# A change to a kernel

A Trainium2 kernel in raw Bass. Each change is traced through the code before it is run; then its result is given, and at the end why.

## The inputs

From the reference program:

~~~python
D_MODEL = 1024
BATCH = 1
SEQ = 1024
DEPTH = 1
DSA_HEADS = D_MODEL // 128
DSA_HEAD_DIM = 64
DSA_LATENT = D_MODEL // 8
IDX_HEADS = 4
IDX_DIM = 32
TOPK_MAX = 256
DIFF_HEADS = D_MODEL // 256
DIFF_QK_DIM = 64
DIFF_V_DIM = 2 * DIFF_QK_DIM
DSA_OUT = DSA_HEADS * DSA_HEAD_DIM
DIFF_OUT = DIFF_HEADS * DIFF_V_DIM
MIX_WIDTH = DSA_OUT + DIFF_OUT
IN_SPLITS = (DSA_HEADS * DSA_HEAD_DIM,
             DSA_LATENT,
             IDX_HEADS * IDX_DIM,
             IDX_DIM,
             IDX_HEADS,
             DIFF_HEADS * 2 * DIFF_QK_DIM,
             DIFF_HEADS * 2 * DIFF_QK_DIM,
             DIFF_HEADS * DIFF_V_DIM)
IN_WIDTH = sum(IN_SPLITS)
Q_BLOCK = 128
N_GROUPS = 4
EXPERTS_PER_GROUP = 8
N_EXPERTS = N_GROUPS * EXPERTS_PER_GROUP
EXPERT_TOPK = 2
D_EXPERT = D_MODEL // 4
EPS = 1e-6
kernel_name = "hybrid_dsa_diffattn_hmoe_block"
_drawn_inputs = setup_inputs
def setup_inputs(seed: int = 0) -> dict:
    key = jax.random.key(seed)
    ks = jax.random.split(key, 26)
    f32 = jnp.float32
    D = D_MODEL
    def nrm(k, shape, std):
        return jax.random.normal(k, shape, f32) * std
    def gain(k, shape):
        return 1.0 + 0.05 * jax.random.normal(k, shape, f32)
    return {
        "x": nrm(ks[0], (BATCH, SEQ, D), 1.0),
        "c": nrm(ks[1], (BATCH, D), 1.0),
        "w_ada": nrm(ks[2], (DEPTH, D, 6 * D), 0.5 * D ** -0.5),
        "b_ada": nrm(ks[3], (DEPTH, 6 * D), 0.02),
        "g_attn": gain(ks[4], (DEPTH, D)),
        "w_in": nrm(ks[5], (DEPTH, D, IN_WIDTH), D ** -0.5),
        "g_kv": gain(ks[6], (DEPTH, DSA_LATENT)),
        "w_uk": nrm(ks[7], (DEPTH, DSA_HEADS, DSA_LATENT, DSA_HEAD_DIM), DSA_LATENT ** -0.5),
        "w_uv": nrm(ks[8], (DEPTH, DSA_HEADS, DSA_LATENT, DSA_HEAD_DIM), DSA_LATENT ** -0.5),
        "lam_q1": nrm(ks[9], (DEPTH, DIFF_QK_DIM), 0.1),
        "lam_k1": nrm(ks[10], (DEPTH, DIFF_QK_DIM), 0.1),
        "lam_q2": nrm(ks[11], (DEPTH, DIFF_QK_DIM), 0.1),
        "lam_k2": nrm(ks[12], (DEPTH, DIFF_QK_DIM), 0.1),
        "g_sub": gain(ks[13], (DEPTH, DIFF_V_DIM)),
        "w_out": nrm(ks[14], (DEPTH, MIX_WIDTH, D), MIX_WIDTH ** -0.5),
        "g_moe": gain(ks[15], (DEPTH, D)),
        "w_group": nrm(ks[16], (DEPTH, D, N_GROUPS), D ** -0.5),
        "b_group": nrm(ks[17], (DEPTH, N_GROUPS), 0.01),
        "w_router": nrm(ks[18], (DEPTH, D, N_EXPERTS), D ** -0.5),
        "b_router": nrm(ks[19], (DEPTH, N_EXPERTS), 0.01),
        "w_gate": nrm(ks[20], (DEPTH, N_EXPERTS, D, D_EXPERT), D ** -0.5),
        "w_up": nrm(ks[21], (DEPTH, N_EXPERTS, D, D_EXPERT), D ** -0.5),
        "w_down": nrm(ks[22], (DEPTH, N_EXPERTS, D_EXPERT, D), D_EXPERT ** -0.5),
        "g_final": gain(ks[23], (D,)),
    }
def setup_inputs(seed=0):
    import zlib
    import numpy as np
    out = dict(_drawn_inputs(seed))
    spreads = {}
    factors = {'g_kv': 7.386,
     'lam_q1': 8.0,
     'lam_k1': 8.0,
     'lam_k2': 43.744,
     'g_sub': 5.134,
     'g_moe': 3.457,
     'b_group': 8.0,
     'b_router': 8.0,
     'lam_q2': 8.0}
    for name, (base, spread) in spreads.items():
        noise = np.random.default_rng([zlib.crc32(name.encode()), seed]).standard_normal(out[name].shape)
        drawn = base * np.exp(spread * noise) if base else spread * noise
        out[name] = __import__('jax').numpy.asarray(drawn.astype(out[name].dtype))
    for name, factor in factors.items():
        out[name] = (out[name] * factor).astype(out[name].dtype)
    return out
~~~

## The kernel

This version passes the check below. Parts that the changes do not touch are left out, as marked.

~~~python
import math
from contextlib import ExitStack
import concourse.bass as bass
from concourse import mybir
F32 = mybir.dt.float32
I32 = mybir.dt.int32
U32 = mybir.dt.uint32
ALU = mybir.AluOpType
ACT = mybir.ActivationFunctionType
AX_X = mybir.AxisListType.X
P = 128
BANK = 512
# ... lines 13 to 18 left out
def hybrid_layer(nc, x, c, w_ada, b_ada, g_attn, w_in, g_kv, w_uk, w_uv, lam_q1, lam_k1, lam_q2, lam_k2,
                 g_sub, w_out, g_moe, w_group, b_group, w_router, b_router, w_gate, w_up, w_down, g_final, out):
    _, S, D = x.shape
    T = S // P
    KC = D // P
    _, NH, LAT, DH = w_uk.shape
    DV = g_sub.shape[1]
    QD = lam_q1.shape[1]
    NG = w_group.shape[2]
    NE = w_router.shape[2]
    EPG = NE // NG
    NR = NG + NE
    DE = w_gate.shape[3]
    IH = 4
    ID = 32
    OFF_LAT = NH * DH
    OFF_FQ = OFF_LAT + LAT + IH * ID + ID + IH
# ... lines 36 to 38 left out
    TOPK = min(256, S // 4)
    T0 = TOPK // P
    EPS = 1e-6
    LAM0 = 0.8 - 0.6 * math.exp(0.0)
    NEG = -1e30
    LOW = -3.0e38
    NOV = 2 * S // P
    NT = NE + NOV
    MODC = 2 * KC
    NROW = 6 * D // BANK - 4
# ... lines 49 to 55 left out
    assert D == 1024 and S == 1024 and DH == 64 and QD == 64 and DV == 128 and LAT == 128
    assert NH == 2 * UNITS and NDIFF == UNITS and DE == 256 and NE == 32 and NG == 4 and T0 == 2
# ... lines 58 to 63 left out
    NS = len(sel_tiles)
    h2_dram = nc.dram_tensor("h2_rows", [S, D], F32, kind="Internal").ap()
    mod_dram = nc.dram_tensor("modulation_row", [1, NROW * BANK], F32, kind="Internal").ap()
    y_dram = nc.dram_tensor("expert_rows", [NT * P, D], F32, kind="Internal").ap()
    ctx = ExitStack()
    with ctx:
        def sb(name, shape, dt=F32):
            return ctx.enter_context(nc.sbuf_tensor(name, shape, dt))
        def sem(name):
            return ctx.enter_context(nc.semaphore(name))
# ... lines 74 to 86 left out
        HT = sb("HT", [P, KC, S])
        QKV = sb("QKV", [P, 6 * 4096])
        X = sb("X", [P, 8192])
        SC = sb("SC", [P, SCW])
        BIAS = sb("BIAS", [P, 3, S])
        R = sb("R", [P, S])
        ident = sb("ident", [P, P])
        ones = sb("ones", [P, P])
        before = sb("before", [P, P])
# ... lines 96 to 101 left out
        cact = sb("cact", [P, KC])
# ... lines 103 to 107 left out
        gsub = sb("gsub", [P, DV])
        lam2 = sb("lam2", [P, 4])
        wuk = sb("wuk", [P, NH, DH])
        wuv = sb("wuv", [P, NH, DH])
        wgr = sb("wgr", [P, KC, NR])
        bgr = sb("bgr", [P, NR])
        iw = sb("iw", [P, T, IH])
        tk = sb("tk", [P, 6, NS], U32)
        cnt = sb("cnt", [P, 2, NS])
# ... lines 117 to 122 left out
        logits = sb("logits", [P, T, NR])
        rt = sb("rt", [P, 14, T])
        lst = sb("lst", [P, NT], I32)
        slot = sb("slot", [P, 2, T], I32)
        idx = sb("idx", [P, 2], I32)
        ovi = sb("ovi", [P, NOV + 2], I32)
        PS = ctx.enter_context(nc.psum_tensor("PS", [P, 8, BANK], F32))
        vrows = BIAS[0:MODC + 2 * KC, 0, 0:P]
        lamv = BIAS[:, 1, 0:4 * QD].rearrange("p (a n) -> p a n", a=4)
        ada = [QKV[:, 4096 * i:4096 * (i + 1)].rearrange("p (j n) -> p j n", j=KC) for i in range(4)]
        WI = QKV[:, 4 * 4096:4 * 4096 + KC * NIDX].rearrange("p (j n) -> p j n", j=KC)
        brow = QKV[0:1, 18720:18720 + 2 * BANK].rearrange("p (a n) -> p a n", a=2)
        mrow = QKV[0:1, 22560:22560 + 2 * BANK].rearrange("p (a n) -> p a n", a=2)
# ... lines 136 to 142 stand in the diff
        zero_rows = X[:, 7 * S:8 * S]
        k_at = {"dsa": 0, "diff": 4 * 4096}
        q_at = {"dsa": 2 * 4096, "diff": 3 * 4096}
        vd = QKV[:, 4096:2 * 4096].rearrange("p (t n) -> p t n", t=T)
        vf = QKV[:, 5 * 4096:6 * 4096]
        HF = HT[:, :, :].rearrange("p k n -> p (k n)")
        more = {"diff": HF[:, 0:4 * S], "dsa": QKV[:, 5 * 4096:6 * 4096]}
        sc_buf = {kind: [X[:, 0:2 * S], X[:, 2 * S:4 * S], m[:, 0:2 * S]] for kind, m in more.items()}
        qst = {kind: [X[:, 4 * S:5 * S], m[:, 2 * S:3 * S]] for kind, m in more.items()}
        kst = {kind: [X[:, 5 * S:6 * S], m[:, 3 * S:4 * S]] for kind, m in more.items()}
        PT = X[:, 6 * S:8 * S].rearrange("p (g n) -> p g n", g=4)
# ... lines 154 to 158 left out
        h2T = SC[:, 2 * D:4 * D].rearrange("p (a n) -> p a n", a=2)
        junk = BIAS[:, 1, :]
        proj = BIAS[:, 2, :].rearrange("p (a n) -> p a n", a=2)
        def scores(kind, k, m):
            n, c0 = place(k)
            return sc_buf[kind][n][:, m * S + c0:m * S + c0 + P * (T - k)]
        def at(a, q):
            return a * 2 + q // T, q // T % 2, q % T
        def dist(t):
            return R[:, S - P * (t + 1):S]
        consts, pchain = sem("consts"), sem("pchain")
# ... lines 170 to 178 stand in the diff
        cols_ps, cols_sb, cexp_done, cact_done = sem("cols_ps"), sem("cols_sb"), sem("cexp_done"), sem("cact_done")
        sq_done, rstd_done, xn_done = sem("sq_done"), sem("rstd_done"), sem("xn_done")
        xt_ps, xt_act, xt_dve, aff_done = sem("xt_ps"), sem("xt_act"), sem("xt_dve"), sem("aff_done")
        wcopy = sem("wcopy")
        iqk_ps, iqk_sb, lat_ps, lat_sb, lat_sq, lat_rstd, ckv_done = (
            sem(n) for n in ("iqk_ps", "iqk_sb", "lat_ps", "lat_sb", "lat_sq", "lat_rstd", "ckv_done"))
        ckvT_ps, ckvT_sb = sem("ckvT_ps"), sem("ckvT_sb")
        ix_ps, ix_relu, ix_acc, ix_mask = sem("ix_ps"), sem("ix_relu"), sem("ix_acc"), sem("ix_mask")
        kv_ps, kv_sb, pj_ps, pj_sb = sem("kv_ps"), sem("kv_sb"), sem("pj_ps"), sem("pj_sb")
        dchain, sel_done = sem("dchain"), sem("sel_done")
        at_s = {k: {n: sem(f"{k}_{n}") for n in (
            "qk_loaded", "bias_ready", "qk_done", "max_done", "exp_done", "tr_done", "pt_act", "pt_dve",
            "pv_done", "o_done", "ot_done", "ot_copied")} for k in ("diff", "dsa")}
        for n in ("o_square", "o_rstd"):
            at_s["diff"][n] = sem("diff_" + n)
        wo_in, gf_in = sem("wo_in"), sem("gf_in")
        op_ps, x2_done, x2_sq, x2_rstd, h2_done = (
            sem(n) for n in ("op_ps", "x2_done", "x2_sq", "x2_rstd", "h2_done"))
        h2_out = [sem(f"h2_out{i}") for i in range(2)]
        h2T_ps, h2T_sb, lg_ps, lg_sb = (sem(n) for n in ("h2T_ps", "h2T_sb", "lg_ps", "lg_sb"))
        gexp_done, gmax_done, e2_in, e2_done, sel_ps, sel_in = (
            sem(n) for n in ("gexp_done", "gmax_done", "e2_in", "e2_done", "sel_ps", "sel_in"))
        oh_done, lst_ps, route_done = sem("oh_done"), sem("lst_ps"), sem("route_done")
        w_in_s = [sem(f"w_expert{i}") for i in range(4)]
        xg_in = [sem(f"xg_in{i}") for i in range(2)]
        y_out = [sem(f"y_out{i}") for i in range(2)]
        idx_done, t_ps, t_sb, gu_ps, sg_done, hid_done, ht_ps, ht_sb, dn_ps, y_sb, rows_out = (
            sem(n) for n in ("idx_done", "t_ps", "t_sb", "gu_ps", "sg_done", "hid_done", "ht_ps",
                             "ht_sb", "dn_ps", "y_sb", "rows_out"))
        yg_in = [sem(f"yg_in{i}") for i in range(4)]
        cb_done, fin_sq, fin_rstd, fin_done, fin_out = (
            sem(n) for n in ("cb_done", "fin_sq", "fin_rstd", "fin_done", "fin_out"))
        WE = [QKV[:, 6144 * i:6144 * (i + 1)] for i in range(4)]
        WGU = [w[:, 0:4096].rearrange("p (g c n) -> p c g n", g=2, c=KC) for w in WE]
# ... lines 213 to 219 left out
        hh_done, x2_half = sem("hh_done"), sem("x2_half")
# ... lines 221 to 226 left out
        gx = HF[:, 3584:3584 + T * NG].rearrange("p (t g) -> p t g", g=NG)
        gk = HF[:, 3616:3616 + T * NG].rearrange("p (t g) -> p t g", g=NG)
# ... lines 229 to 237 left out
        win_d = w_in[0].rearrange("(j p) n -> p j n", p=P)
# ... lines 239 to 241 left out
        passed, zero_done, fill_out = sem("passed"), sem("zero_done"), sem("fill_out")
        def settle(eng):
            eng.sem_inc(passed, 1)
        def start_at(eng, names):
            for kind in ("diff", "dsa"):
                for n in names:
                    if n in at_s[kind]:
                        eng.sem_inc(at_s[kind][n], AT)
        block = ctx.enter_context(nc.Block())
        @block.sync
        def _(sp):
            sp.dma_start(vrows[0:MODC, :], b_ada[0, 0:2 * D].rearrange("(j p) -> j p", p=P)).then_inc(vec_in, 16)
            for i, v in enumerate((c, g_attn)):
                sp.dma_start(vrows[MODC + KC * i:MODC + KC * (i + 1), :], v[0].rearrange("(j p) -> j p", p=P)
                             ).then_inc(vec_in, 16)
            for t in range(0, T, 2):
                sp.dma_start(XT[:, t:t + 2, :], x[0, P * t:P * (t + 2), :].rearrange("(t p) d -> p t d", p=P)
                             ).then_inc(x_in[t // 2], 16)
            sp.dma_start(WI, win_d[:, :, OFF_LAT:OFF_FQ]).then_inc(wi_in, 16)
            def ada_load(i):
                sp.dma_start(ada[i % 4], w_ada[0, :, BANK * i:BANK * (i + 1)].rearrange("(j p) n -> p j n", p=P)
                             ).then_inc(ada_in[i % 4], 16)
            def b_load(r):
                sp.dma_start(brow[:, r % 2, :], b_ada[:, BANK * (4 + r):BANK * (5 + r)]).then_inc(b_in[r % 2], 16)
            for i in range(4):
                ada_load(i)
            for r in range(2):
                b_load(r)
# ... lines 270 to 278 stand in the diff
                if r + 2 < NROW:
# ... lines 280 to 285 stand in the diff
            sp.wait_ge(zero_done, 1)
            for j in range(NOV - 12):
                sp.dma_start(y_dram[(NE + j) * P:(NE + j + 1) * P, :], zero_rows).then_inc(fill_out, 16)
            with sp.Fori(2, 8) as a:
                for b in range(2):
                    sp.wait_ge(pj_ps, 4 * a + 2 * b - 2)
                    sp.dma_start(WS[:, b], win_d[:, :, bass.ds(a * (2 * P) + (OFF_FQ + P * (b - 4)), P)]
                                 ).then_inc(ws_in[b], 16)
                    sp.dma_start(y_dram[bass.ds(a * (2 * P) + (NE + NOV - 16 + b) * P, P), :], zero_rows
                                 ).then_inc(fill_out, 16)
            sp.wait_ge(at_s["diff"]["pv_done"], 24 * UNITS + AT)
            sp.dma_start(wo, w_out[0].rearrange("(k p) n -> p k n", p=P)).then_inc(wo_in, 16)
            sp.wait_ge(at_s["dsa"]["pv_done"], 24 * UNITS + AT)
            for i in range(2):
                sp.wait_ge(row_out[i], 8 * NROW)
            sp.dma_start(mod_rows[:, 0:D], mod_dram[:, 0:D].partition_broadcast(P).rearrange("p o n -> p (o n)")
                         ).then_inc(vec_in, 16)
# ... lines 303 to 348 left out
            sp.sem_inc(rows_out, 1)
# ... lines 350 to 354 left out
        def _(pool):
# ... lines 356 to 363 left out
            pool.memset(ones[:, :], 1.0).then_inc(consts, 1)
# ... lines 365 to 370 left out
                      allow_small_or_imprecise_dtypes=True).then_inc(consts, 1)
            pool.iota(tok[:, :], pattern=[[P, T]], base=0, channel_multiplier=1,
                      allow_small_or_imprecise_dtypes=True).then_inc(consts, 1)
            link(pool.iota(R[:, :], pattern=[[1, S]], base=P - S, channel_multiplier=-1,
                           allow_small_or_imprecise_dtypes=True))
            pool.affine_select(out=R[:, :], in_=R[:, :], compare_op=ALU.is_ge, fill=NEG, base=S - P,
                               pattern=[[-1, S]], channel_multiplier=1).then_inc(consts, 1)
            for i, v in enumerate((2.0 ** (-8 / NDIFF), 2.0 ** (-8 / NDIFF), 2.0 ** (-8 / NH), 2.0 ** (-16 / NH))):
                link(pool.memset(slopes[:, i:i + 1], v))
            def rstd(col, n, width, scale=1.0):
                link(pool.tensor_scalar(ss[:, col:col + n], ss[:, col:col + n], 1.0 / width, EPS, ALU.mult, ALU.add))
# ... lines 382 to 396 stand in the diff
                    pool.tensor_scalar(w[:, j, :], w[:, j, :], cact[:, j:j + 1], 0.0, ALU.mult, ALU.add
                                       ).then_inc(pchain, 1)
                link.n += KC
# ... lines 400 to 406 stand in the diff
                pool.wait_ge(ix_acc, IH * (i + 1))
# ... lines 408 to 413 stand in the diff
                dst, src = ((qst[kind][p], q_at[kind]), (kst[kind][p], k_at[kind]))[i % 2]
                if isinstance(u, int):
                    pool.wait_ge(at_s["diff"]["qk_done"], 16 * (UNITS - 1) + AT)
                    part = QKV[:, u * S + src + c0:u * S + src + c0 + S // 2]
                else:
                    pool.wait_ge(s["qk_done"], (u - 1) * 16 + AT)
                    settle(pool)
                    part = QKV[:, bass.ds(u * S + (src + c0), S // 2)]
                pool.tensor_copy(dst[:, c0:c0 + S // 2], part).then_inc(s["qk_loaded"], 1)
            def diff_bias(p):
                pool.tensor_scalar(BIAS[:, p, :], R[:, :], slopes[:, 0:1], 0.0, ALU.mult, ALU.add
                                   ).then_inc(at_s["diff"]["bias_ready"], 1)
            def next_slopes(c0, factor):
                link(pool.tensor_scalar(slopes[:, c0:c0 + 2], slopes[:, c0:c0 + 2], factor, 0.0, ALU.mult, ALU.add))
# ... lines 428 to 435 left out
            def dsa_bias(u, i):
# ... lines 437 to 440 left out
                n, c0 = bias_place(i)
                pool.wait_ge(s["max_done"], u * 16 + (0 if i == 1 else i - 2) + AT)
                settle(pool)
                pool.tensor_scalar(BIAS[:, n, c0:c0 + w], src, slopes[:, 2 + m:3 + m], 0.0, ALU.mult, ALU.add
                                   ).then_inc(s["bias_ready"], 1)
            pool.wait_ge(pj_sb, 32)
            for dst, src in ((qst["diff"][0], q_at["diff"]), (kst["diff"][0], k_at["diff"])):
                pool.tensor_copy(dst, QKV[:, src:src + S]).then_inc(at_s["diff"]["qk_loaded"], 2)
# ... lines 449 to 486 left out
            with pool.Fori(0, UNITS // 2) as a:
                link.loop(a, 2)
                for p in range(2):
                    u = a * 2 + p
                    for i in range(3, 2 * T):
                        dsa_bias(u, i)
                        if i in (3, 6, 9, 11):
                            k = (3, 6, 9, 11).index(i)
# ... lines 495 to 554 left out
                if t + 4 < T:
                    fetch(t + 4)
        @block.scalar
        def _(act):
            start_at(act, ("exp_done", "pt_act", "o_square", "ot_copied"))
            act.dma_start(gkv[:, :], g_kv.partition_broadcast(P).rearrange("p o n -> p (o n)")).then_inc(small_in, 16)
            act.dma_start(gsub[:, :], g_sub.partition_broadcast(P).rearrange("p o n -> p (o n)")).then_inc(small_in, 16)
            for i, v in enumerate((lam_q1, lam_k1, lam_q2, lam_k2)):
                act.dma_start(lamv[:, i, :], v.partition_broadcast(P).rearrange("p o n -> p (o n)")
                              ).then_inc(small_in, 16)
            act.dma_start(bgr[:, 0:NG], b_group.partition_broadcast(P).rearrange("p o n -> p (o n)")
# ... lines 566 to 575 stand in the diff
                act.wait_ge(x_in[t // 2], 16)
# ... lines 577 to 582 stand in the diff
            for g in range(0, 2 * KC, 2):
# ... lines 584 to 604 stand in the diff
                if n >= 2:
                    act.wait_ge(ix_acc, n - 1)
# ... lines 607 to 615 stand in the diff
            for n in range(2 * UNITS):
                act.wait_ge(kv_ps, n + 1)
                act.activation(QKV[:, k_at["dsa"] + BANK * n:k_at["dsa"] + BANK * (n + 1)], PS[:, 4 + n % 2, :], ACT.Copy).then_inc(kv_sb, 1)
            for t in range(T):
                act.wait_ge(kv_ps, 2 * UNITS + t + 1)
                act.activation(vd[:, t, :], PS[:, 4 + t % 2, :], ACT.Copy).then_inc(kv_sb, 1)
            for i in range(2):
                act.wait_ge(row_out[i], 8 * NROW)
            for a0, a1, scale in ((0, 4, DH ** -0.5), (4, 8, 1.0)):
                with act.Fori(a0, a1) as a:
                    for n in range(4):
                        act.wait_ge(pj_ps, 4 * a + n + 1)
                        act.activation(QKV[:, bass.ds(a * (4 * BANK) + (2 * 4096 + BANK * n), BANK)], PS[:, n, :],
                                       ACT.Copy, scale=scale).then_inc(pj_sb, 1)
            def exp(kind, a, q, m):
# ... lines 631 to 633 left out
                act.activation(sc, sc, ACT.Exp, bias=nmx[:, k % 4, m:m + 1], scale=-1.0,
                               accum_out=rs[:, k % 4, m:m + 1]).then_inc(s["exp_done"], 1)
            def keep_turned(kind, a, q, i):
# ... lines 637 to 641 left out
                act.activation(PT[:, g % 4, 0:P * (b1 - b0)], PS[:, 4 + g % 2, 0:P * (b1 - b0)], ACT.Copy
# ... lines 643 to 649 left out
            def copy_out(kind, a, q):
# ... lines 651 to 653 left out
                act.activation(HF[:, bass.ds(chunk * S + P * (T - 1 - k), P)] if not isinstance(chunk, int)
                               else HF[:, chunk * S + P * (T - 1 - k):chunk * S + P * (T - k)],
                               PS[:, 6 + k % 2, 256:384], ACT.Copy).then_inc(at_s[kind]["ot_copied"], 1)
# ... lines 657 to 659 left out
            for kind in ("diff", "dsa"):
                with act.Fori(0, UNITS // 2) as a:
                    for q in range(2 * T):
# ... lines 663 to 676 left out
                        elif kind == "diff":
# ... lines 678 to 695 left out
            for t in range(T + 2):
# ... lines 697 to 702 left out
                if t >= 2:
                    for h in range(2):
# ... lines 705 to 707 left out
                        act.activation(h2T[:, t % 2, BANK * h:BANK * (h + 1)], PS[:, 4 + h, :], ACT.Copy
                                       ).then_inc(h2T_sb, 1)
            act.wait_ge(gmax_done, 1)
            act.activation(gx, gx, ACT.Exp).then_inc(gexp_done, 1)
            act.wait_ge(e2_in, 1)
            act.activation(rt[:, 3, :], rt[:, 3, :], ACT.Exp).then_inc(e2_done, 1)
            def ev_t(e, b):
# ... lines 715 to 717 left out
                act.activation(hgT[b], PS[:, 0:2, :].rearrange("p a n -> p (a n)"), ACT.Copy).then_inc(t_sb, 1)
# ... lines 719 to 723 left out
            def ev_h(e, b):
# ... lines 725 to 727 left out
                act.activation(hidT[b], PS[:, 4 + 3 * b, 0:DE], ACT.Copy).then_inc(ht_sb, 1)
# ... lines 729 to 760 left out
        @block.vector
        def _(dve):
            start_at(dve, ("max_done", "pt_dve", "o_done"))
            link = Chain(dve, dchain)
            dve.wait_ge(cols_ps, 1)
            dve.tensor_copy(cols[:, :], PS[:, 6, 0:MODC + 2 * KC]).then_inc(cols_sb, 1)
            dve.wait_ge(cols_sb, 1)
            dve.wait_ge(cexp_done, 1)
            link(dve.tensor_scalar(cexp[:, :], cexp[:, :], 1.0, None, ALU.add))
            link(dve.reciprocal(cexp[:, :], cexp[:, :]))
            dve.tensor_tensor(cact[:, :], cexp[:, :], cols[:, MODC:MODC + KC], ALU.mult).then_inc(cact_done, 1)
# ... lines 772 to 790 stand in the diff
            link(dve.tensor_tensor(sc1[:, :], sc1[:, :], cols[:, MODC + KC:MODC + 2 * KC], ALU.mult))
            dve.tensor_copy(cexp[:, :], sc1[:, :]).then_inc(aff_done, 1)
            for g in range(1, 2 * KC, 2):
# ... lines 794 to 802 stand in the diff
                dve.tensor_scalar(iw[:, t, :], PS[:, 4 + t % 2, LAT:LAT + IH], IH ** -0.5, None, ALU.mult
                                  ).then_inc(lat_sb, 1)
            dve.wait_ge(lat_sb, 2 * T)
            for n in range(IH * NS):
                t, h = sel_tiles[n // IH], n % IH
                w = P * (t + 1)
                dst = SC[:, sc_off[t]:sc_off[t] + w]
                dve.wait_ge(ix_relu, n + 1)
                if h == 0:
                    dve.tensor_scalar(dst, RL[:, n % 2, 0:w], iw[:, t, h:h + 1], None, ALU.mult).then_inc(ix_acc, 1)
                else:
# ... lines 814 to 819 stand in the diff
                                         scalar=ss[:, T + t:T + t + 1], in1=gkv[:, :], op0=ALU.mult, op1=ALU.mult
                                         ).then_inc(ckv_done, 1)
            u_, bit, trial, mask, thr, keep = (tk[:, i, :] for i in range(6))
            link(dve.memset(u_.bitcast(F32), 0.0))
            link(dve.memset(bit.bitcast(F32), -0.0))
            dve.wait_ge(ix_mask, NS)
            def threshold(src):
                link(dve.tensor_scalar(mask.bitcast(I32), src.bitcast(I32), 31, -1, ALU.arith_shift_right,
                                       ALU.bitwise_xor))
                link(dve.scalar_tensor_tensor(out=thr.bitcast(I32), in0=mask.bitcast(I32), scalar=-2147483648,
                                              in1=src.bitcast(I32), op0=ALU.bitwise_or, op1=ALU.bitwise_xor))
            with dve.Fori(0, 32) as it:
                link.loop(it, 6 + NS)
# ... lines 833 to 841 left out
                link.n += NS
# ... lines 843 to 863 left out
            dve.sem_inc(sel_done, 1)
            def score(kind, a, q, m):
# ... lines 866 to 871 left out
                n, c0 = (p, S - w) if kind == "diff" else bias_place(2 * k + m)
                dve.tensor_tensor_reduce(
                    scores(kind, k, m), PS[:, 2 * m:2 * m + 2, :].rearrange("p a n -> p (a n)")[:, 0:w],
                    BIAS[:, n, c0:c0 + w], -1.0, 3.0e38, ALU.add, ALU.min, nmx[:, k % 4, m:m + 1]
# ... lines 876 to 884 left out
            def norm(kind, a, q):
# ... lines 886 to 895 left out
                link(dve.tensor_scalar(rin[:, r, 1:2], rin[:, r, 1:2], lam2[:, 0:1], None, ALU.mult))
# ... lines 897 to 899 left out
            def sub_norm(kind, a, q):
                u, _, k = at(a, q)
                if kind == "diff":
                    dve.wait_ge(at_s[kind]["o_rstd"], u * T + k + 1 + AT)
                    dve.scalar_tensor_tensor(out=osb[:, k % 2, :], in0=osb[:, k % 2, :],
                                             scalar=oss[:, 2 + k % 2:3 + k % 2], in1=gsub[:, :], op0=ALU.mult,
# ... lines 906 to 944 left out
            dve.wait_ge(vec_in, 16 * 4)
            for t in range(T + 3):
                if t < T:
                    for h in range(2):
                        n = 2 * t + h
                        part = slice(BANK * h, BANK * (h + 1))
# ... lines 951 to 953 left out
                        dve.tensor_tensor(proj[:, h, :], PS[:, n % 4, :], rows[0][:, part], ALU.mult
# ... lines 955 to 958 left out
                        elif n == 2:
                            dve.wait_ge(x_in[1], 16 + 16 * (T - 1))
                        ins = dve.tensor_tensor(XT[:, t, part], proj[:, h, :], XT[:, t, part], ALU.add)
                        ins.then_inc(x2_half, 1)
                    dve.wait_ge(x2_half, 2 * t + 2)
                    dve.sem_inc(x2_done, 1)
# ... lines 965 to 976 left out
                if t >= 3:
                    q = t - 3
                    dve.wait_ge(lg_ps, q + 1)
                    dve.tensor_tensor(logits[:, q, :], PS[:, 6 + q % 2, 0:NR], bgr[:, :], ALU.add
# ... lines 981 to 983 left out
            gl, el = logits[:, :, 0:NG], logits[:, :, NG:NR]
# ... lines 985 to 992 left out
            link(dve.tensor_tensor(gx, gl, over(v1, NG), ALU.subtract))
            link(dve.tensor_scalar(gk, gx, 0.0, None, ALU.is_ge))
            link(dve.tensor_scalar(tmp2[:, 0, :], iota_t[:, 0:NE], -1.0, float(NE), ALU.mult, ALU.add))
            link(dve.tensor_tensor(gk, gk, tmp2[:, 0, 0:NG].unsqueeze(1).to_broadcast([P, T, NG]), ALU.mult))
            link(dve.tensor_reduce(key, gk, AX_X, ALU.max))
            link(dve.tensor_tensor(gk, gk, over(key, NG), ALU.is_equal))
            dve.sem_inc(gmax_done, 1)
# ... lines 1000 to 1003 left out
            link(dve.tensor_tensor(em.rearrange("p t (g e) -> p t g e", g=NG),
                                   el.rearrange("p t (g e) -> p t g e", g=NG),
                                   gk.unsqueeze(3).to_broadcast([P, T, NG, EPG]), ALU.add))
# ... lines 1007 to 1125 left out
        def _(pe):
            start_at(pe, ("qk_done", "tr_done", "pv_done", "ot_done"))
            pe.wait_ge(consts, 8)
            pe.wait_ge(vec_in, 16 * 3)
# ... lines 1130 to 1132 left out
            for g in range(2 * KC):
# ... lines 1134 to 1136 left out
                for i in range(4):
                    end = pe.transpose(PS[:, g % 4, P * i:P * (i + 1)], XT[:, 4 * half + i, P * j:P * (j + 1)],
                                        ident[:, :])
                end.then_inc(xt_ps, 1)
                if g == 3:
                    for b in range(4):
                        pe.wait_ge(acc_cols, b + 1)
                        for q in range(4):
                            end = pe.matmul(PS[:, 7, 4 * b + q:4 * b + q + 1], ada[b][:, 0, P * q:P * (q + 1)],
                                             ones[:, 0:1], start=True, stop=True)
                        end.then_inc(ada_done, 1)
            pe.wait_ge(xt_act, KC)
            pe.wait_ge(xt_dve, KC)
            pe.wait_ge(wcopy, 6)
            for n in range(4):
                for j in range(KC):
# ... lines 1153 to 1158 stand in the diff
                for j in range(KC):
# ... lines 1160 to 1166 stand in the diff
                if n >= 2:
# ... lines 1168 to 1185 stand in the diff
                    end = pe.transpose(PS[:, 4 + n, P * i:P * (i + 1)], ckv[:, P * (4 * n + i):P * (4 * n + i + 1)],
                                        ident[:, :])
                end.then_inc(ckvT_ps, 1)
            pe.wait_ge(ckvT_sb, 2)
            for n in range(2 * UNITS):
                if n >= 2:
                    pe.wait_ge(kv_sb, n - 1)
                pe.matmul(PS[:, 4 + n % 2, :], wuk[:, n // 2 * 2:n // 2 * 2 + 2, :].rearrange("p h d -> p (h d)"),
                          ckvT[:, BANK * (n % 2):BANK * (n % 2 + 1)], start=True, stop=True).then_inc(kv_ps, 1)
            for t in range(T):
                pe.wait_ge(kv_sb, 2 * UNITS + t - 1)
                pe.matmul(PS[:, 4 + t % 2, :], ckvT[:, P * t:P * (t + 1)],
                          wuv[:, :, :].rearrange("p h d -> p (h d)"), start=True, stop=True).then_inc(kv_ps, 1)
            def project(b, half):
                for j in range(KC):
                    end = pe.matmul(PS[:, 2 * b + half, :], WS[:, b, j, :], HT[:, j, BANK * half:BANK * (half + 1)],
                                     start=(j == 0), stop=(j == KC - 1))
                end.then_inc(pj_ps, 1)
            def project_rows(b, half):
                for i in range(4):
                    t = 4 * half + i
                    for j in range(KC):
                        end = pe.matmul(PS[:, 2 * b + half, P * i:P * (i + 1)], HT[:, j, P * t:P * (t + 1)],
                                         WS[:, b, j, :], start=(j == 0), stop=(j == KC - 1))
                end.then_inc(pj_ps, 1)
            pe.wait_ge(ix_relu, IH * NS)
            for b in range(2):
                pe.wait_ge(ws_in[b], 16)
                for half in range(2):
                    project(b, half)
            for a0, a1, what in ((1, 6, project), (6, 8, project_rows)):
                with pe.Fori(a0, a1) as a:
                    for b in range(2):
                        pe.wait_ge(ws_in[b], a * 16 + 16)
# ... lines 1220 to 1224 left out
            def qk(kind, a, q, m):
# ... lines 1226 to 1230 left out
                for c0 in range(0, w, BANK):
                    c1 = min(c0 + BANK, w)
                    end = pe.matmul(PS[:, 2 * m + c0 // BANK, 0:c1 - c0],
                                     qst[kind][p][DH * m:DH * (m + 1), P * t:P * (t + 1)],
                                     kst[kind][p][DH * m:DH * (m + 1), c0:c1], start=True, stop=True)
                end.then_inc(s["qk_done"], 1)
            def turn(kind, a, q, i):
# ... lines 1238 to 1242 left out
                for b in range(b0, b1):
                    end = pe.transpose(PS[:, 4 + g % 2, P * (b - b0):P * (b - b0 + 1)],
                                        scores(kind, k, m)[:, P * b:P * (b + 1)], ident[:, :])
                end.then_inc(s["tr_done"], 1)
            def pv(kind, a, q, i):
# ... lines 1248 to 1253 left out
                for b in range(b0, b1):
                    v = (vd[:, b, bass.ds(u * (2 * DH) + DH * m, DH)] if kind == "dsa"
                         else vf[:, bass.ds(u * S + P * b, DV)])
                    end = pe.matmul(PS[:, 6 + k % 2, width * m:width * (m + 1)],
                                     PT[:, g % 4, P * (b - b0):P * (b - b0 + 1)], v, start=(b == 0),
                                     stop=(b == T - 1 - k))
                end.then_inc(s["pv_done"], 1)
# ... lines 1261 to 1308 left out
            for t in range(T + 3):
                if t < T:
                    for h in range(2):
# ... lines 1312 to 1314 left out
                        for k in range(KC):
                            end = pe.matmul(PS[:, n % 4, :], HT[:, k, P * t:P * (t + 1)],
                                             wo[:, k, BANK * h:BANK * (h + 1)], start=(k == 0), stop=(k == KC - 1))
                        end.then_inc(op_ps, 1)
                if 2 <= t < T + 2:
                    q = t - 2
                    pe.wait_ge(h2_done, q + 1)
                    for h in range(2):
                        if q:
                            pe.wait_ge(h2T_sb, 2 * (q - 1) + h + 1)
                        for i in range(4):
                            end = pe.transpose(PS[:, 4 + h, P * i:P * (i + 1)],
                                                h2[:, q % 2, P * (4 * h + i):P * (4 * h + i + 1)], ident[:, :])
                        end.then_inc(h2T_ps, 1)
                if t >= 3:
# ... lines 1330 to 1333 left out
                    for j in range(KC):
                        end = pe.matmul(PS[:, 6 + q % 2, 0:NR], h2T[:, q % 2, P * j:P * (j + 1)],
                                         wgr[:, j, :], start=(j == 0), stop=(j == KC - 1))
                    end.then_inc(lg_ps, 1)
# ... lines 1338 to 1340 left out
            pe.matmul(PS[:, 1, 0:T * NE], ones[:, :], chosen, start=True, stop=True).then_inc(sel_ps, 1)
            for i in range(2 * T):
                pe.wait_ge(oh_done, 2 * i + 2)
                end = pe.matmul(PS[:, 2, 0:NT], ohr[i], oht[i], start=(i == 0), stop=(i == 2 * T - 1))
            end.then_inc(lst_ps, 1)
            pe.wait_ge(route_done, 1)
            def turn_rows(e, b, arrived):
# ... lines 1348 to 1350 left out
                for c_ in range(KC):
                    end = pe.transpose(PS[:, c_ // 4, P * (c_ % 4):P * (c_ % 4 + 1)],
                                        xg[b].rearrange("p (k c) -> p c k", c=KC)[:, c_, :], ident[:, :])
                end.then_inc(t_ps, 1)
            def gate_up(e, b, w, arrived):
# ... lines 1356 to 1359 left out
                for c_ in range(KC):
                    end = pe.matmul(PS[:, 2 + b, :], hgT[b][:, P * c_:P * (c_ + 1)], WGU[w][:, c_, :, :],
                                     start=(c_ == 0), stop=(c_ == KC - 1))
                end.then_inc(gu_ps, 1)
            def turn_hidden(e, b):
# ... lines 1365 to 1367 left out
                for c_ in range(2):
                    end = pe.transpose(PS[:, 4 + 3 * b, P * c_:P * (c_ + 1)],
                                        hid[b].rearrange("p (k c) -> p c k", c=2)[:, c_, :], ident[:, :])
                end.then_inc(ht_ps, 1)
            def down_proj(e, b, w):
# ... lines 1373 to 1375 left out
                for h in range(2):
                    for c_ in range(2):
                        end = pe.matmul(PS[:, 5 + h, :], hidT[b][:, P * c_:P * (c_ + 1)],
                                         WDN[w][:, c_, BANK * h:BANK * (h + 1)], start=(c_ == 0), stop=(c_ == 1))
                end.then_inc(dn_ps, 1)
# ... lines 1381 to 1408 left out
_INS = ["x", "c", "w_ada", "b_ada", "g_attn", "w_in", "g_kv", "w_uk", "w_uv", "lam_q1", "lam_k1", "lam_q2", "lam_k2",
        "g_sub", "w_out", "g_moe", "w_group", "b_group", "w_router", "b_router", "w_gate", "w_up", "w_down", "g_final"]
# ... lines 1411 to 1426 left out
~~~

## The check

Each version is built for the chip and then run in the instruction-level simulator with its race detector on. The run must end, and the outputs must be finite and agree with the reference within bounds. A version can fail by a data race, a semaphore race, a deadlock, NaN or inf, wrong values, a read of memory that it has not written, or a refusal by the build. The simulator fills memory that was never written with NaN and refuses most reads of bytes that still belong to an earlier tile. The race detector takes semaphore waits and drains, with what follows from them, as order. Queue order serves between TensorE's matmuls and transposes, except in the row-tile case below; on another engine it does not order a compute instruction's write after an earlier compute instruction's read, whatever the distance. It also counts as data races, when nothing orders them, two engines on one PSUM bank and 32-partition quadrant, reads included; two matmuls from different row tiles of one tiling mode into one bank and quadrant; and two Pool instructions in which different Q7 cores both read or both write the same 16 partitions, the cores being counted from each operand's start partition. A wait on an engine's compute instruction covers its earlier compute instructions. Most reads of SBUF or PSUM bytes last written under another tensor's name are refused, padding included.

## Change 1, to the kernel above

~~~diff
--- before.py
+++ after.py
@@ -136,7 +136,8 @@
         WIK = QKV[:, 5 * 4096:5 * 4096 + KC * P].rearrange("p (j n) -> p j n", j=KC)
         WD = QKV[:, 5 * 4096 + 1024:5 * 4096 + 1024 + KC * (LAT + IH)].rearrange("p (j n) -> p j n", j=KC)
         XT = X[:, :].rearrange("p (t d) -> p t d", t=T)
-        iqT, ikT = X[:, 0:S], X[:, S:2 * S]
+        iqT = [X[:, S * i:S * (i + 1)] for i in (0, 5, 6, 7)]
+        ikT = X[:, S:2 * S]
         ckvT, ckv = X[:, 0:S], X[:, 2 * S:3 * S]
         RL = X[:, 3 * S:5 * S].rearrange("p (a n) -> p a n", a=2)
         WS = X[:, 5 * S:7 * S].rearrange("p (a j n) -> p a j n", a=2, j=KC)
@@ -170,9 +171,10 @@
         small_in = sem("small_in")
         x_in = [sem(f"x_in{i}") for i in range(T // 2)]
         ada_in = [sem(f"ada_in{i}") for i in range(4)]
-        vec_in, acc_cols, ada_done, acc_rows, arow_ps, arow_sb = (
-            sem(n) for n in ("vec_in", "acc_cols", "ada_done", "acc_rows", "arow_ps", "arow_sb"))
+        vec_in, acc_cols, ada_done, acc_rows, acc_pool, arow_ps, arow_sb = (
+            sem(n) for n in ("vec_in", "acc_cols", "ada_done", "acc_rows", "acc_pool", "arow_ps", "arow_sb"))
         b_in, row_out = [sem(f"b_in{i}") for i in range(2)], [sem(f"row_out{i}") for i in range(2)]
+        iq_zero = sem("iq_zero")
         mod_rows_in, gmoe_in, rows_done = sem("mod_rows_in"), sem("gmoe_in"), sem("rows_done")
         wi_in, ws_in = sem("wi_in"), [sem(f"ws_in{i}") for i in range(2)]
         lam_ready, lam_exp, op_sb = sem("lam_ready"), sem("lam_exp"), sem("op_sb")
@@ -270,9 +272,6 @@
             for i in range(4):
                 sp.wait_ge(ada_done, i + 1)
                 ada_load(4 + i)
-            sp.wait_ge(xt_ps, 16)
-            for i in range(2):
-                sp.dma_start(WS[:, i], win_d[:, :, P * i:P * (i + 1)]).then_inc(ws_in[i], 16)
             for r in range(NROW):
                 sp.wait_ge(arow_sb, r + 1)
                 sp.dma_start(mod_dram[:, BANK * r:BANK * (r + 1)], mrow[:, r % 2, :]).then_inc(row_out[r % 2], 16)
@@ -280,6 +279,9 @@
                     b_load(r + 2)
                 if r + 4 < NROW:
                     ada_load(8 + r)
+            sp.wait_ge(ix_ps, IH * NS)
+            for i in range(2):
+                sp.dma_start(WS[:, i], win_d[:, :, P * i:P * (i + 1)]).then_inc(ws_in[i], 16)
             for i in range(2, 4):
                 sp.wait_ge(pj_ps, 2 * (i - 1))
                 sp.dma_start(WS[:, i % 2], win_d[:, :, P * i:P * (i + 1)]).then_inc(ws_in[i % 2], 16)
@@ -382,15 +384,16 @@
                 return pool.tensor_tensor(ss[:, col:col + n], ss[:, col:col + n], neghalf[:, 0:n], ALU.pow)
             pool.wait_ge(sq_done, T)
             rstd(0, T, D).then_inc(rstd_done, 1)
-            pool.wait_ge(xt_ps, 2 * KC)
-            pool.memset(zero_rows, 0.0).then_inc(zero_done, 1)
             pool.wait_ge(wi_in, 16)
             for k in range(4):
                 pool.tensor_copy(WIK[:, :, ID * k:ID * (k + 1)], WI[:, :, LAT + IH * ID:LAT + IH * ID + ID]
                                  ).then_inc(wcopy, 1)
             pool.tensor_copy(WD[:, :, 0:LAT], WI[:, :, 0:LAT]).then_inc(wcopy, 1)
             pool.tensor_copy(WD[:, :, LAT:LAT + IH], WI[:, :, NIDX - IH:NIDX]).then_inc(wcopy, 1)
-            for r in range(NROW):
+            pool.wait_ge(xt_ps, 2 * KC)
+            for iq in iqT:
+                pool.memset(iq, 0.0).then_inc(iq_zero, 1)
+            for r in (4, 5):
                 w = ada[r % 4]
                 pool.wait_ge(ada_in[r % 4], 16 * (r // 4 + 2))
                 for j in range(KC):
@@ -400,7 +403,7 @@
                 pool.wait_ge(pchain, link.n)
                 for n in (4, 2):
                     link(pool.tensor_tensor(w[:, 0:n, :], w[:, 0:n, :], w[:, n:2 * n, :], ALU.add))
-                pool.tensor_tensor(w[:, 0, :], w[:, 0, :], w[:, 1, :], ALU.add).then_inc(acc_rows, 1)
+                pool.tensor_tensor(w[:, 0, :], w[:, 0, :], w[:, 1, :], ALU.add).then_inc(acc_pool, 1)
             pool.wait_ge(lat_sq, T)
             rstd(T, T, LAT).then_inc(lat_rstd, 1)
             for i, t in enumerate(sel_tiles):
@@ -408,6 +411,8 @@
                 diag = SC[:, sc_off[t] + P * t:sc_off[t] + P * (t + 1)]
                 pool.affine_select(out=diag, in_=diag, compare_op=ALU.is_ge, fill=LOW, base=0,
                                    pattern=[[-1, P]], channel_multiplier=1).then_inc(ix_mask, 1)
+            pool.wait_ge(ix_ps, IH * NS)
+            pool.memset(zero_rows, 0.0).then_inc(zero_done, 1)
             def load_qk(kind, u, p, i):
                 s = at_s[kind]
                 c0 = S // 2 * (i // 2)
@@ -566,10 +571,6 @@
                           ).then_inc(small_in, 16)
             act.dma_start(bgr[:, NG:NR], b_router.partition_broadcast(P).rearrange("p o n -> p (o n)")
                           ).then_inc(small_in, 16)
-            act.dma_start(wuk[:, :, :], w_uk[0].rearrange("h c d -> c h d")).then_inc(small_in, 16)
-            act.dma_start(wuv[:, :, :], w_uv[0].rearrange("h c d -> c h d")).then_inc(small_in, 16)
-            act.dma_start(wgr[:, :, 0:NG], w_group[0].rearrange("(j p) n -> p j n", p=P)).then_inc(small_in, 16)
-            act.dma_start(wgr[:, :, NG:NR], w_router[0].rearrange("(j p) n -> p j n", p=P)).then_inc(small_in, 16)
             act.wait_ge(cols_sb, 1)
             act.activation(cexp[:, :], cols[:, MODC:MODC + KC], ACT.Exp, scale=-1.0).then_inc(cexp_done, 1)
             for t in range(T):
@@ -577,6 +578,10 @@
                 if t:
                     act.wait_ge(sq_done, t)
                 act.activation(BIAS[:, 2, :], XT[:, t, :], ACT.Square, accum_out=ss[:, t:t + 1]).then_inc(sq_done, 1)
+            act.dma_start(wuk[:, :, :], w_uk[0].rearrange("h c d -> c h d")).then_inc(small_in, 16)
+            act.dma_start(wuv[:, :, :], w_uv[0].rearrange("h c d -> c h d")).then_inc(small_in, 16)
+            act.dma_start(wgr[:, :, 0:NG], w_group[0].rearrange("(j p) n -> p j n", p=P)).then_inc(small_in, 16)
+            act.dma_start(wgr[:, :, NG:NR], w_router[0].rearrange("(j p) n -> p j n", p=P)).then_inc(small_in, 16)
             act.wait_ge(lam_ready, 2)
             act.activation(lam2[:, 2:4], lam2[:, 0:2], ACT.Exp).then_inc(lam_exp, 1)
             act.wait_ge(aff_done, 1)
@@ -584,21 +589,22 @@
                 act.wait_ge(xt_ps, g + 1)
                 act.activation(HT[:, g // 2, 0:BANK], PS[:, g % 4, :], ACT.Identity, bias=mod[:, g // 2:g // 2 + 1],
                                scale=sc1[:, g // 2:g // 2 + 1]).then_inc(xt_act, 1)
+            act.wait_ge(iq_zero, IH)
             for n in range(4):
                 act.wait_ge(iqk_ps, n + 1)
-                act.activation((iqT if n < 2 else ikT)[:, BANK * (n % 2):BANK * (n % 2 + 1)], PS[:, n, :], ACT.Copy
-                               ).then_inc(iqk_sb, 1)
+                part = slice(BANK * (n % 2), BANK * (n % 2 + 1))
+                if n < 2:
+                    for h in range(IH):
+                        rows_h = slice(ID * h, ID * (h + 1))
+                        act.activation(iqT[h][rows_h, part], PS[rows_h, n, :], ACT.Copy).then_inc(iqk_sb, 1)
+                else:
+                    act.activation(ikT[:, part], PS[:, n, :], ACT.Copy).then_inc(iqk_sb, 1)
             for t in range(T):
                 act.wait_ge(lat_sb, 2 * t + 2)
                 if t:
                     act.wait_ge(lat_sq, t)
                 act.activation(BIAS[:, 2, 0:LAT], X[:, 2 * S + LAT * t:2 * S + LAT * (t + 1)], ACT.Square,
                                accum_out=ss[:, T + t:T + t + 1]).then_inc(lat_sq, 1)
-            def keep_row(r):
-                act.wait_ge(arow_ps, r + 1)
-                if r >= 2:
-                    act.wait_ge(row_out[r % 2], 16 * (r // 2))
-                act.activation(mrow[:, r % 2, :], PS[0:1, 6 + r % 2, :], ACT.Copy).then_inc(arow_sb, 1)
             for n in range(IH * NS):
                 t = sel_tiles[n // IH]
                 act.wait_ge(ix_ps, n + 1)
@@ -607,9 +613,6 @@
                 act.activation(RL[:, n % 2, 0:P * (t + 1)],
                                PS[:, 2 * (n % 2):2 * (n % 2) + 2, :].rearrange("p a n -> p (a n)")[:, 0:P * (t + 1)],
                                ACT.Relu, scale=ID ** -0.5).then_inc(ix_relu, 1)
-                if n % 3 == 1 and n > 1:
-                    keep_row(n // 3 - 1)
-            keep_row(NROW - 1)
             for n in range(2):
                 act.wait_ge(ckvT_ps, n + 1)
                 act.activation(ckvT[:, BANK * n:BANK * (n + 1)], PS[:, 4 + n, :], ACT.Copy).then_inc(ckvT_sb, 1)
@@ -772,19 +775,24 @@
             dve.wait_ge(rstd_done, 1)
             for t in range(T):
                 dve.tensor_scalar(XT[:, t, :], XT[:, t, :], ss[:, t:t + 1], None, ALU.mult).then_inc(xn_done, 1)
-            dve.wait_ge(small_in, 16 * 12)
-            for i in range(2):
-                dve.tensor_tensor_reduce(lamv[:, 2 * i, :], lamv[:, 2 * i, :], lamv[:, 2 * i + 1, :], 1.0, 0.0,
-                                         ALU.mult, ALU.add, lam2[:, i:i + 1]).then_inc(lam_ready, 1)
-            link(dve.tensor_scalar(gsub[:, :], gsub[:, :], 1.0 - LAM0, None, ALU.mult))
+            def ada_sums(b, count):
+                w = ada[b]
+                link(dve.tensor_scalar(w[:, 0, :], w[:, 0, :], cact[:, 0:1], None, ALU.mult))
+                for j in range(1, KC):
+                    link(dve.scalar_tensor_tensor(out=w[:, 0, :], in0=w[:, j, :], scalar=cact[:, j:j + 1],
+                                                  in1=w[:, 0, :], op0=ALU.mult, op1=ALU.add))
+                dve.sem_inc(count, 1)
+            def keep_row(r):
+                dve.wait_ge(arow_ps, r + 1)
+                dve.wait_ge(b_in[r % 2], 16 * (r // 2 + 1))
+                if r >= 2:
+                    dve.wait_ge(row_out[r % 2], 16 * (r // 2))
+                dve.tensor_tensor(mrow[:, r % 2, :], PS[0:1, 6 + r % 2, :], brow[:, r % 2, :], ALU.add
+                                  ).then_inc(arow_sb, 1)
             dve.wait_ge(cact_done, 1)
             for i in range(4):
                 dve.wait_ge(ada_in[i], 16)
-                link(dve.tensor_scalar(ada[i][:, 0, :], ada[i][:, 0, :], cact[:, 0:1], None, ALU.mult))
-                for j in range(1, KC):
-                    link(dve.scalar_tensor_tensor(out=ada[i][:, 0, :], in0=ada[i][:, j, :], scalar=cact[:, j:j + 1],
-                                                  in1=ada[i][:, 0, :], op0=ALU.mult, op1=ALU.add))
-                dve.sem_inc(acc_cols, 1)
+                ada_sums(i, acc_cols)
             dve.wait_ge(ada_done, 4)
             link(dve.tensor_tensor(mod[:, 0:2 * KC], PS[:, 7, 0:2 * KC], cols[:, 0:2 * KC], ALU.add))
             link(dve.tensor_scalar(sc1[:, :], mod[:, KC:2 * KC], 1.0, None, ALU.add))
@@ -794,9 +802,19 @@
                 dve.wait_ge(xt_ps, g + 1)
                 dve.tensor_scalar(HT[:, g // 2, BANK:2 * BANK], PS[:, g % 4, :], sc1[:, g // 2:g // 2 + 1],
                                   mod[:, g // 2:g // 2 + 1], ALU.mult, ALU.add).then_inc(xt_dve, 1)
+            for r in range(4):
+                dve.wait_ge(ada_in[r], 32)
+                ada_sums(r, acc_rows)
+            dve.wait_ge(small_in, 16 * 12)
+            for i in range(2):
+                dve.tensor_tensor_reduce(lamv[:, 2 * i, :], lamv[:, 2 * i, :], lamv[:, 2 * i + 1, :], 1.0, 0.0,
+                                         ALU.mult, ALU.add, lam2[:, i:i + 1]).then_inc(lam_ready, 1)
+            link(dve.tensor_scalar(gsub[:, :], gsub[:, :], 1.0 - LAM0, None, ALU.mult))
             dve.wait_ge(lam_exp, 1)
             link(dve.tensor_tensor(lam2[:, 0:1], lam2[:, 3:4], lam2[:, 2:3], ALU.subtract))
             link(dve.tensor_scalar(lam2[:, 0:1], lam2[:, 0:1], -LAM0, None, ALU.add))
+            for r in range(4):
+                keep_row(r)
             for t in range(T):
                 dve.wait_ge(lat_ps, t + 1)
                 dve.tensor_copy(ckv[:, LAT * t:LAT * (t + 1)], PS[:, 4 + t % 2, 0:LAT]).then_inc(lat_sb, 1)
@@ -814,6 +832,14 @@
                     dve.wait_ge(ix_acc, n)
                     dve.scalar_tensor_tensor(out=dst, in0=RL[:, n % 2, 0:w], scalar=iw[:, t, h:h + 1], in1=dst,
                                              op0=ALU.mult, op1=ALU.add).then_inc(ix_acc, 1)
+                if n in (9, 14):
+                    r = 6 if n == 9 else 7
+                    dve.wait_ge(ada_in[r % 4], 48)
+                    ada_sums(r % 4, acc_rows)
+                elif n in (17, 19):
+                    keep_row(4 if n == 17 else 5)
+            keep_row(6)
+            keep_row(7)
             dve.wait_ge(lat_rstd, 1)
             for t in range(T):
                 dve.scalar_tensor_tensor(out=ckv[:, LAT * t:LAT * (t + 1)], in0=ckv[:, LAT * t:LAT * (t + 1)],
@@ -1153,6 +1179,17 @@
                     end = pe.matmul(PS[:, n, :], WI[:, j, LAT:LAT + P] if n < 2 else WIK[:, j, :],
                                      HT[:, j, BANK * (n % 2):BANK * (n % 2 + 1)], start=(j == 0), stop=(j == KC - 1))
                 end.then_inc(iqk_ps, 1)
+            def ada_row(r):
+                if r in (4, 5):
+                    pe.wait_ge(acc_pool, r - 3)
+                else:
+                    pe.wait_ge(acc_rows, r + 1 if r < 4 else r - 1)
+                if r >= 2:
+                    pe.wait_ge(arow_sb, r - 1)
+                pe.matmul(PS[0:1, 6 + r % 2, :], ones[:, 0:1], ada[r % 4][:, 0, :], start=True, stop=True
+                          ).then_inc(arow_ps, 1)
+            for r in range(4):
+                ada_row(r)
             for t in range(T):
                 if t >= 2:
                     pe.wait_ge(lat_sb, 2 * (t - 1))
@@ -1160,7 +1197,7 @@
                     end = pe.matmul(PS[:, 4 + t % 2, 0:LAT + IH], HT[:, j, P * t:P * (t + 1)], WD[:, j, :],
                                      start=(j == 0), stop=(j == KC - 1))
                 end.then_inc(lat_ps, 1)
-            pe.wait_ge(iqk_sb, 4)
+            pe.wait_ge(iqk_sb, 2 * IH + 2)
             for n in range(IH * NS):
                 t, h = sel_tiles[n // IH], n % IH
                 w = P * (t + 1)
@@ -1168,18 +1205,11 @@
                     pe.wait_ge(ix_relu, n - 1)
                 for c0 in range(0, w, BANK):
                     c1 = min(c0 + BANK, w)
-                    end = pe.matmul(PS[:, 2 * (n % 2) + c0 // BANK, 0:c1 - c0], iqT[ID * h:ID * (h + 1), P * t:P * (t + 1)],
-                                     ikT[ID * h:ID * (h + 1), c0:c1], start=True, stop=True)
+                    end = pe.matmul(PS[:, 2 * (n % 2) + c0 // BANK, 0:c1 - c0], iqT[h][:, P * t:P * (t + 1)],
+                                    ikT[:, c0:c1], start=True, stop=True)
                 end.then_inc(ix_ps, 1)
-                if n % 3 == 2:
-                    r = n // 3
-                    pe.wait_ge(acc_rows, r + 1)
-                    if r >= 2:
-                        pe.wait_ge(arow_sb, r - 1)
-                    pe.matmul(PS[0:1, 6 + r % 2, :], ones[:, 0:1], ada[r % 4][:, 0, :], start=True, stop=False)
-                    pe.wait_ge(b_in[r % 2], 16 * (r // 2 + 1))
-                    pe.matmul(PS[0:1, 6 + r % 2, :], ones[0:1, 0:1], brow[:, r % 2, :], start=False, stop=True
-                              ).then_inc(arow_ps, 1)
+                if n in (12, 16, 20, 23):
+                    ada_row(4 + (12, 16, 20, 23).index(n))
             pe.wait_ge(ckv_done, T)
             for n in range(2):
                 for i in range(4):
~~~

### Trace

**Step 1. The hunks in order.**
- iqT becomes four [128, 1024] views at X columns S·0, S·5, S·6 and S·7. ikT stays at S..2S.
- Semaphores acc_pool and iq_zero are new.
- SP: the first two WS loads move behind `ix_ps >= IH*NS`.
- Pool: the zero_rows memset moves later, four memsets of iqT are added, and row sums are kept only for r = 4, 5, counted on acc_pool.
- ACT: the wuk, wuv and two wgr DMAs move behind the squares. iqT is written per head on 32 rows. keep_row leaves.
- DVE: ada_sums and keep_row are defined, and the lam products move from before the column sums to after the odd HT evacuations. Row sums 0–3 and keep_row 0–3 are added, and rows 6, 7 and keep_row 4–7 go in or after the index loop.
- PE: ada_row replaces the two-matmul row. The iqk_sb count becomes 10. Index matmuls contract 128 rows.

**Step 2. The iqT views.** X has 8192 columns and the last view ends at 8192, so all are in range. RL holds 3S..5S, ckv 2S..3S and ikT S..2S, so no view meets them. The overlaps are WS (5S..7S), zero_rows (7S..8S), ckvT (0..S) and XT (all of X). XT is last read by the transposes, and Pool memsets after `pool.wait_ge(xt_ps, 2 * KC)`, that is 16. ACT writes after `act.wait_ge(iq_zero, IH)`. Each slice, such as `iqT[3][96:128, part]`, starts on a quadrant and takes PSUM from the same rows. Rows outside a head are zero and ikT is finite, so a 128-row product equals the old 32-row one.

**Step 3. The reuse of those columns.** SP loads WS and Pool memsets zero_rows only after `ix_ps >= IH*NS`. With T = 8 and T0 = 2, six tiles would make NS = 6 and the count 24; the line that builds sel_tiles is left out. TensorE completes matmuls in program order, as the Trainium skill states on its TensorE page, so the last count covers every iqT read. ckvT is written after ckvT_ps, later on PE than all index matmuls. iqk_sb counts 2·4 + 2 = 10, and PE waits for `2 * IH + 2`. These places close.

**Step 4. Row sums.** NROW is 6144/512 − 4 = 8. Loads 4..7 bring ada_in[0..3] to 32, and DVE waits for 32 for r = 0..3. Load 8 follows arow_sb ≥ 1, and Pool for r = 4 waits for 16·(1+2) = 48. DVE waits for 48 for r = 6, 7. PE waits for acc_rows 1, 2, 3, 4, then acc_pool 1, 2, then acc_rows 5, 6 (r − 1). The counts agree. Bank 6 + r%2 is rewritten at r only after arow_sb ≥ r − 1, which is keep_row(r−2). The operand brow[r%2] is reloaded after arow_sb ≥ r + 1, so DVE has read it. The tensor_tensor in keep_row takes one PSUM input, which VectorE allows.

**Step 5. The moved lam block: which waits go with it?** ACT's order is unchanged here:
`act.wait_ge(lam_ready, 2)`, the Exp into lam2, `act.wait_ge(aff_done, 1)`, then `for g in range(0, 2 * KC, 2):` with `act.wait_ge(xt_ps, g + 1)` and the increment of xt_act.
So no even HT evacuation can begin before lam_ready is 2.

lam_ready was raised before the column sums. It is now raised only after DVE's whole loop `for g in range(1, 2 * KC, 2)`, the four row sums and `dve.wait_ge(small_in, 16 * 12)`. Can DVE finish that loop while ACT stands at lam_ready?

**Step 6. Run it by hand.** PE's transposes write `PS[:, g % 4, ...]` for g = 0..15.
- g = 0..3 fill banks 0..3, and xt_ps reaches 4. At g = 3 the column sums pass into bank 7, ada_done becomes 4, and DVE makes mod and sc1 and raises aff_done.
- DVE g = 1: xt_ps ≥ 2, bank 1 is evacuated and xt_dve = 1. DVE g = 3: xt_ps ≥ 4, bank 3 is evacuated and xt_dve = 2.
- DVE g = 5: it waits for xt_ps ≥ 6, so PE must have done g = 4 and g = 5.
- PE g = 4 writes bank 0, whose g = 0 content only ACT reads, with `PS[:, g % 4, :]` at g = 0. ACT has not done so, as lam_ready is 0.

Whether PE waits at g = 4 stands in lines 1134 to 1136, which are left out. The printed lines still decide much. Sixteen results pass through four banks, and each is read once by ACT or DVE. A version that passes must hold PE back from bank 0 until xt_act ≥ 1. Otherwise g = 4 would overwrite unread data and race with ACT's read, both of which the check reports. In the printed text xt_act and xt_dve are otherwise waited on only after all transposes (`pe.wait_ge(xt_act, KC)`), which cannot protect the bank.

**Step 7. The cycle.** PE at g = 4 waits for ACT's evacuation of g = 0. ACT waits for lam_ready ≥ 2. DVE, which alone raises lam_ready, waits at g = 5 for xt_ps ≥ 6, which PE raises after g = 5. In the old order DVE raised lam_ready before the column sums, with no need of xt_ps, so the cycle did not exist.

Can another path free it? The small_in DMAs are issued by ACT ahead of its lam wait, so they arrive, but DVE does not reach that wait. Pool's memsets wait for xt_ps 16, and Pool raises nothing on lam_ready or xt_act. SP's loads 4..7 land and raise only ada_in. No engine outside the three can break the ring.

**Step 8. The remaining places, briefly.** The moved weight DMAs on ACT still have DVE's wait on small_in between them and their destinations' first use: small_in still totals 16·12. DVE's later `dve.wait_ge(lam_exp, 1)` adds no further cycle. The in-loop keep_row(4) at n = 17 needs ada_row(4), which PE issues after index matmul n = 12, already behind ix_relu, and Pool's r = 4 sum needs only load 8. That part would run if it were reached.

**Step 9. Weighing.** Buffers, counts and operand rules of the new index layout and row sums hold. The one fault is the order of the lam products on DVE against ACT's early wait on lam_ready. It holds on every schedule, since each of the three queues is in order, and is met at the fifth transpose group, before any output. Were the unprinted guard absent, the failure would be a race or lost data in the reused banks instead, but the passing version could not do without it. The forecast is a hang.

Verdict before the run: it deadlocks (chance of passing: 3 in 100).

### Result

The version deadlocked.

~~~text
DeadlockException: Deadlock detected!
simulate(): machine quiescent with 65 timeline(s) still parked — deadlock:
  core 0 I-1530: parked on SemWait { wait: SyncWait { sync_type: semaphore, id: 129, ant_name: Some("lam_ready"), wait_mode: sem_ge_imm, wait_value: Some(2), wait_reg: None }, receive_overhead_ns: 8 }
  core 0 I-3100: parked on SemWait { wait: SyncWait { sync_type: semaphore, id: 139, ant_name: Some("xt_ps"), wait_mode: sem_ge_imm, wait_value: Some(6), wait_reg: None }, receive_overhead_ns: 7 }
  core 0 I-519: parked on SemWait { wait: SyncWait { sync_type: semaphore, id: 139, ant_name: Some("xt_ps"), wait_mode: sem_ge_imm, wait_value: Some(16), wait_reg: None }, receive_overhead_ns: 35 }
[cut]
~~~

## Trying a fix

Step 7 found this ring: I-1530 is ACT at lam_ready ≥ 2, I-3100 is DVE at xt_ps ≥ 6, and I-519, Pool at xt_ps ≥ 16, only follows. The message is cut. ACT's Exp must move behind its evacuations, leaving DVE's new order intact.

~~~diff
--- before.py
+++ after.py
@@ -583,6 +583,4 @@
             act.dma_start(wgr[:, :, 0:NG], w_group[0].rearrange("(j p) n -> p j n", p=P)).then_inc(small_in, 16)
             act.dma_start(wgr[:, :, NG:NR], w_router[0].rearrange("(j p) n -> p j n", p=P)).then_inc(small_in, 16)
-            act.wait_ge(lam_ready, 2)
-            act.activation(lam2[:, 2:4], lam2[:, 0:2], ACT.Exp).then_inc(lam_exp, 1)
             act.wait_ge(aff_done, 1)
             for g in range(0, 2 * KC, 2):
@@ -600,4 +598,6 @@
                 else:
                     act.activation(ikT[:, part], PS[:, n, :], ACT.Copy).then_inc(iqk_sb, 1)
+            act.wait_ge(lam_ready, 2)
+            act.activation(lam2[:, 2:4], lam2[:, 0:2], ACT.Exp).then_inc(lam_exp, 1)
             for t in range(T):
                 act.wait_ge(lat_sb, 2 * t + 2)
~~~

ACT now reaches every even evacuation and the iqT and ikT copies without DVE's lam products. These copies need only Pool's zeroing and PE's projections, both ahead of any wait on keep_row. DVE then gets lam_exp before keep_row(0), and lat_sb follows. No count changes. The risk is a hidden fault in the row sums or index layout, neither of which has run yet; their traced counts and buffers close. Chance of passing: 88 in 100.

The patched version passed the check.

The pass confirms that the ring is open and that the row sums and the index layout, which had not run before, hold in the simulator; the patched version was not run on a chip. The patch cures the fault and gives up only the Exp's place ahead of the evacuations. "ACT's Exp must move behind its evacuations" is too strong: DVE's lam products ahead of its evacuation loop would also break the ring.

## Why change 1 failed

The rule is in the code: each queue runs its instructions in order, and a wait that no instruction or DMA already issued will meet must be met by a queue that can still advance. In the passing kernel DVE's lam products stood before the column sums, so lam_ready needed no xt_ps. A chip would hang too: the Trainium skill's page on debugging hangs names unsatisfiable semaphore waits as a usual cause of hangs (not run).

The trace in hindsight. Steps 5 to 7 decided it and hold: the removed and re-placed lam block, the waits left on ACT, and the hand run to DVE's stop. Recounted: xt_ps 4 after g = 3, twelve small_in loads, iqk_sb 2·4 + 2 = 10, and the ada_in and acc_rows values all agree.

Step 6 rested on a left-out PE guard before g = 4, argued from the bank reuse. A deadlock with xt_ps short of 6 supports it and settles the doubt between a hang and a race or lost data in the reused banks. Step 3's NS = 6 also leaned on a left-out line, though the printed index 23 for the last row agrees. Step 2's list of overlaps is incomplete: the first score buffer at X columns 0..2S, `kst` at 5S..6S and `PT` at 6S..8S also meet the iqT views. They do no harm, since they are filled only for the attention, behind the index matmuls. For the rest, the pass of the patched version bears out steps 2 to 4 and step 8, most of whose code lay behind the deadlock.

To carry over. When a producer block is moved later on one queue, find the consumer queue's wait and list what that queue does after it; if the producer's new place depends on any of that work, here through a shared PSUM bank ring, the queues deadlock.
